# A change to a kernel

A Trainium2 kernel in raw Bass. Each change is traced through the code before it is run; then its result is given, and at the end why.

## The inputs

From the reference program:

~~~python
D_MODEL = 1024
BATCH = 1
SEQ = 256
DEPTH = 4
N_MIXERS = 3
N_MLA_LAYERS = (DEPTH + 2) // 3
N_SWA_LAYERS = (DEPTH + 1) // 3
N_FOX_LAYERS = DEPTH // 3
BLOCK = 128
NEG_INF = -1e30
RMS_EPS = 1e-6
LN_EPS = 1e-5
DEEPNORM_ALPHA = (2 * DEPTH) ** 0.25
DEEPNORM_BETA = (8 * DEPTH) ** -0.25
MLA_HEADS = 16
MLA_NOPE_DIM = 64
MLA_ROPE_DIM = 32
MLA_V_DIM = 64
MLA_Q_RANK = 384
MLA_KV_RANK = 256
ROPE_THETA = 10000.0
MLA_WIDTH = MLA_HEADS * MLA_V_DIM
MLA_IN = MLA_Q_RANK + MLA_KV_RANK + MLA_ROPE_DIM + MLA_WIDTH
SWA_Q_HEADS = 16
SWA_KV_HEADS = 4
SWA_GROUP = SWA_Q_HEADS // SWA_KV_HEADS
SWA_HEAD_DIM = 64
WINDOW = 128
SWA_WIDTH = SWA_Q_HEADS * SWA_HEAD_DIM
SWA_KV_WIDTH = SWA_KV_HEADS * SWA_HEAD_DIM
SWA_IN = 2 * SWA_WIDTH + 2 * SWA_KV_WIDTH
FOX_HEADS = 16
FOX_HEAD_DIM = 64
FOX_WIDTH = FOX_HEADS * FOX_HEAD_DIM
FOX_IN = 4 * FOX_WIDTH + FOX_HEADS
DEPTH_2 = 1
POOL_WINDOWS = (2, 4, 8, 16)
POOL_GROUPS = len(POOL_WINDOWS)
POOL_WIDTH = D_MODEL // 2
EPS = 1e-6
def setup_inputs(seed=0):
    out = dict(first_inputs(seed))
    for name, value in second_inputs(seed + 1).items():
        if name != "x":
            out[name + "_2"] = value
    return out
def setup_inputs(seed=0):
    import zlib
    import numpy as np
    out = dict(_drawn_inputs(seed))
    spreads = {}
    factors = {'mla_q_norm': 8.0,
     'mla_kv_norm': 8.0,
     'swa_sinks': 8.0,
     'b_ada_2': 4.449,
     'norm_mix_g_2': 8.0,
     'pool_scale_2': 3.227,
     'norm_ffn_g_2': 23.878,
     'norm_final_g_2': 7.813}
    for name, (base, spread) in spreads.items():
        noise = np.random.default_rng([zlib.crc32(name.encode()), seed]).standard_normal(out[name].shape)
        drawn = base * np.exp(spread * noise) if base else spread * noise
        out[name] = jnp.asarray(drawn.astype(out[name].dtype))
    for name, factor in factors.items():
        out[name] = (out[name] * factor).astype(out[name].dtype)
    return out
~~~

## The kernel

This version passes the check below. Parts that the changes do not touch are left out, as marked.

~~~python
import concourse.bass as bass
import numpy as np
from concourse import mybir
from contextlib import ExitStack
F32 = mybir.dt.float32
F32R = mybir.dt.float32r
U32 = mybir.dt.uint32
ALU = mybir.AluOpType
ACT = mybir.ActivationFunctionType
AX = mybir.AxisListType
P = 128
S = 256
B = S // P
D = 1024
KD = D // P
DEPTH = 4
# ... lines 17 to 20 left out
HEADS = 16
HD = 64
Q_RANK, KV_RANK, ROPE = 384, 256, 32
MLA_DK = HD + ROPE
MLA_IN = Q_RANK + KV_RANK + ROPE + D
LATENT = Q_RANK + KV_RANK
MLA_GATE = LATENT + ROPE
SWA_KV = 4
SWA_GROUP = HEADS // SWA_KV
WINDOW = 128
MOBA_HEADS = 8
AW = MOBA_HEADS * HD
ROT = HD // 4
POOL_WINDOWS = (2, 4, 8, 16)
PG = len(POOL_WINDOWS)
# ... lines 36 to 40 left out
COLS = 512
CK = 4
CHUNK = CK * COLS
PIECE = CHUNK // 2
PACE = 15
PK = CK // 2
# ... lines 47 to 52 stand in the diff
KEPT = [("ident", P), ("iota", NKEYS), ("zeros", P)]
TABLES = KEPT + [("causal", 384), ("band", 384), ("dist", 384), ("tri", P), ("ones", P),
# ... lines 55 to 61 left out
def tables():
    i = np.arange(P)[:, None]
    j = np.arange(P)[None, :]
    own = np.where(j <= i, 0.0, NEG)
# ... lines 66 to 80 left out
def forget_rows():
    rows = np.zeros((P, 2, S), np.float32)
# ... lines 83 to 94 left out
class Unit:
    def __init__(self, plan, kind, dst, how, ktiles=KD, cols=COLS, pieces=0, k0=0, col0=0, tiles=4, width=P, pair=None):
        self.kind, self.dst, self.how = kind, dst, how
        self.ktiles, self.cols, self.pieces, self.k0, self.col0 = ktiles, cols, pieces, k0, col0
        self.tiles, self.width = tiles, width
        self.n = len(plan)
        self.pair = self.n % PAIRS if pair is None else pair
        last = plan[-1].count if plan else {"act": 0, "dve": 0}
        self.count = dict(last)
        self.pieces_done = (plan[-1].pieces_done if plan else 0) + pieces
        self.fulls = (plan[-1].fulls if plan else 0) + (pieces == 0)
        self.part_count = []
        for engine, _ in how:
            engines = ("act", "dve") if engine == "both" else (engine,)
            for e in engines:
                self.count[e] += 1
            self.part_count.append({e: self.count[e] for e in engines})
        plan.append(self)
COPY2 = [("act", "copy"), ("dve", "copy")]
SILU2 = [("act", "silu"), ("act", "silu")]
# ... lines 115 to 121 stand in the diff
            return ctx.enter_context(nc.sbuf_tensor(name, shape, dt))
        def sem(name):
            return ctx.enter_context(nc.semaphore(name))
# ... lines 125 to 140 left out
        sink_exp = sb("sink_exp", [P, 4, 2])
        sink = sb("sink", [P, HEADS])
# ... lines 143 to 148 stand in the diff
        forget = sb("forget", [P, B, HEADS])
        forget_t = sb("forget_t", [P, 3, B, HEADS])
        cum = sb("cum", [P, B, HEADS])
        banks = ctx.enter_context(nc.psum_tensor("banks", [P, 8, COLS], F32))
# ... lines 153 to 159 left out
        def cut(at, *dims):
            n = int(np.prod(dims))
            v = arena[:, at:at + n]
            if len(dims) == 1:
                return v
            names = "abc"[:len(dims)]
            spec = {names[k]: dims[k] for k in range(1, len(dims))}
            return v.rearrange(f"p ({' '.join(names)}) -> p {' '.join(names)}", **spec)
        def bank_of(unit, part):
            return banks[:, 2 * unit.pair + part, :]
        ident = const("ident")
        x_tok = cut(X_TOK, B, D)
        ln_gb = cut(28928, 2, D)
        gain = cut(31232, D)
        mla = dict(h=cut(0, B, MLA_IN), q=cut(3392, B, HEADS * MLA_DK), kv=cut(6464, B, HEADS * 2 * HD),
                   k=cut(10560, B, HEADS * MLA_DK), qT=cut(13632, HEADS, S), kT=cut(17728, HEADS, S),
                   o=cut(10560, B, D), tmp=cut(27200, 4, HEADS, 16), g=cut(28224, LATENT))
# ... lines 177 to 186 stand in the diff
                    cand=cut(24576, PEER_HEADS, TOPK * TOPK), eq=cut(26624, PEER_HEADS, TOPK * TOPK))
        top = [scratch[:, 512 * n:512 * (n + 1)] for n in range(3)]
# ... lines 189 to 197 left out
        backT, x_end, gate2, final_gain, y_end = cut(0, KD, S), cut(2048, B, D), cut(4096, D), cut(5120, D), cut(6144, B, D)
        hidden = arena[:, :].rearrange("p (n t) -> p n t", t=S)
        plan = []
# ... lines 201 to 213 left out
        def feature_units(dst, tiles, how=COPY2):
            return [Unit(plan, "feature", [dst[:, t:t + 2], dst[:, t + 2:t + 4]], how, pieces=4) for t in range(0, tiles, 4)]
# ... lines 216 to 221 stand in the diff
            L = dict(kind=kind, l=l)
            L["xT"] = split_turn_units(KD)
            if kind == "mla":
                L["w_in"] = token_units(mla["h"], MLA_IN)
                L["cT"] = split_turn_units(5)
                L["q_up"] = token_units(mla["q"], HEADS * MLA_DK, ktiles=3, pieces=2)
# ... lines 228 to 238 stand in the diff
                L["q"] = feature_units(attn["qT"], KD)
                L["k"] = feature_units(attn["kT"], KD)
                L["v"] = token_units(attn["v"], D)
# ... lines 242 to 253 stand in the diff
        M["k"] = token_units(moba["k"], AW)
# ... lines 255 to 273 left out
        x_loaded, tables_loaded, ln_loaded, norm_loaded = sem("x_loaded"), sem("tables_loaded"), sem("ln_loaded"), sem("norm_loaded")
        spilled, keys_loaded, end_loaded = sem("spilled"), sem("keys_loaded"), sem("end_loaded")
        piece_hi, piece_lo, hidden_hi, hidden_lo = sem("piece_hi"), sem("piece_lo"), sem("hidden_hi"), sem("hidden_lo")
        fox_loaded, moba_loaded, g2_loaded, aug_loaded = sem("fox_loaded"), sem("moba_loaded"), sem("g2_loaded"), sem("aug_loaded")
        chunk_landed = [sem(f"chunk_landed{s}") for s in range(RAW)]
        piece_used, unit_full = sem("piece_used"), sem("unit_full")
        evac_act, evac_dve = sem("evac_act"), sem("evac_dve")
        x_ready = sem("x_ready")
        ln_used = sem("ln_used")
        dve_order, act_order = sem("dve_order"), sem("act_order")
        var_ready, dev_ready = sem("var_ready"), sem("dev_ready")
        squares_ready, latent_ready, gate_silu = sem("squares_ready"), sem("latent_ready"), sem("gate_silu")
        q_roped, k_built = sem("q_roped"), sem("k_built")
        scores_full, scores_taken, max_ready = sem("scores_full"), sem("scores_taken"), sem("max_ready")
# ... lines 288 to 293 stand in the diff
        a_taken = sem("a_taken")
        wf_split = sem("wf_split")
        key_matched = sem("key_matched")
        hot_ready, g_full, g_taken = sem("hot_ready"), sem("g_full"), sem("g_taken")
        v_full, back_copied, back_full, rms_ready, stored = sem("v_full"), sem("back_copied"), sem("back_full"), sem("rms_ready"), sem("stored")
        pool_dma = sem("pool_dma")
        evac_sem = {"act": evac_act, "dve": evac_dve}
        def wait_full(eng, unit):
            if unit.pieces:
                eng.wait_ge(piece_used, unit.pieces_done)
            else:
                eng.wait_ge(unit_full, unit.fulls)
        def wait_put(eng, units):
            for e in ("act", "dve"):
                counts = [part[e] for u in units for part in u.part_count if e in part]
                if counts:
                    eng.wait_ge(evac_sem[e], max(counts))
# ... lines 311 to 314 left out
        HALF = NKEYS // 2
# ... lines 316 to 331 left out
        def _(pool):
            def load(dst, src, signal):
# ... lines 334 to 369 stand in the diff
            piece = [0]
            def bank_free(unit):
                if unit.n >= PAIRS and unit.pair < PAIRS:
                    wait_put(pe, [plan[unit.n - PAIRS]])
            def take_piece():
                pe.wait_ge(piece_lo, piece[0] + 1)
                s = piece[0] % RING
                return [w[:, s].rearrange("p (k n) -> p k n", n=COLS) for w in (w_hi, w_lo)]
            def drop_piece(mm):
                piece[0] += 1
                mm.then_inc(piece_used, 1)
            def parts_product(out, stationary, moving, first, last, **k):
                pe.matmul(out, stationary[0], moving[0], start=first, stop=False, **k)
                pe.matmul(out, stationary[0], moving[1], start=False, stop=False, **k)
                return pe.matmul(out, stationary[1], moving[0], start=False, stop=last, **k)
            def project(unit):
# ... lines 386 to 388 left out
                for _ in range(unit.pieces):
                    w = take_piece()
                    for kt in range(min(PK, unit.ktiles - k)):
                        first, last = k == 0, k == unit.ktiles - 1
                        a = unit.k0 + k
                        if unit.kind == "token":
                            for b in range(B):
                                mm = parts_product(two[b][:, 0:unit.cols], [x[:, a, b * P:(b + 1) * P] for x in (xT_hi, xT_lo)],
                                                   [x[:, kt, 0:unit.cols] for x in w], first, last)
                        elif unit.kind == "feature":
                            for t in range(4):
                                mm = parts_product(two[t // 2][:, (t % 2) * S:(t % 2 + 1) * S],
                                                   [x[:, kt, t * P:(t + 1) * P] for x in w], [xT_hi[:, a], xT_lo[:, a]],
                                                   first and t % 2 == 0, last, skip_group_check=True)
                        else:
                            for t in range(2):
                                mm = parts_product(two[0][:, t * S:(t + 1) * S], [x[:, kt, t * P:(t + 1) * P] for x in w],
                                                   [xT_hi[:, a], xT_lo[:, a]], first and t == 0, last, skip_group_check=True)
                            for b in range(B):
                                mm = parts_product(two[1][:, b * 256:(b + 1) * 256],
# ... lines 409 to 412 left out
            def turn(unit, src):
                bank_free(unit)
                for t in range(unit.tiles):
                    for b in range(B):
                        c = (unit.col0 + t) * unit.width
                        mm = pe.transpose(bank_of(unit, t // 2)[0:unit.width, (t % 2) * S + b * P:(t % 2) * S + (b + 1) * P],
# ... lines 419 to 425 stand in the diff
                    if g >= 2:
                        pe.wait_ge(scores_taken, g - 1)
                    bank = banks[:, 4 + g % 2]
                    qh, kh = q(h), k(h)
                    if fox:
                        pe.wait_ge(aug_ready, h + 1)
                    for cols, qb, n in (((0, P), 0, P), ((P, 3 * P), 1, 2 * P)):
                        mm = pe.matmul(bank[:, cols[0]:cols[1]], qh[:, qb * P:(qb + 1) * P], kh[:, 0:n],
                                       start=(qb == 0), stop=not fox, skip_group_check=True)
                        if fox:
                            r = HD * (h % 2)
                            mm = pe.matmul(bank[:, cols[0]:cols[1]], attn["aug"][r:r + 48, h % 2, qb * P:(qb + 1) * P],
                                           aug[r:r + 48, 1, 0:n], start=False, stop=True, skip_group_check=True)
                    mm.then_inc(scores_full, 1)
                def turn_probs(h):
                    g = g0 + h
                    pe.wait_ge(probs_ready, g + 1)
                    if g >= 1:
                        pe.wait_ge(probsT_ready, g)
                    for c in range(3):
                        mm = pe.transpose(banks[:, 6, c * P:(c + 1) * P], probs[:, g % 2, c * P:(c + 1) * P], ident)
                    mm.then_inc(probsT_full, 1)
                def outputs(h):
                    g = g0 + h
                    pe.wait_ge(probsT_ready, g + 1)
                    if g >= 1:
                        pe.wait_ge(out_taken, g)
                    o = banks[:, 7, 0:2 * HD]
                    pt = probsT[:, g % 2]
                    pe.matmul(o[:, 0:HD], pt[:, 0:P], v(h, 0), start=True, stop=True, skip_group_check=True)
                    pe.matmul(o[:, HD:2 * HD], pt[:, P:2 * P], v(h, 0), start=False, stop=False, skip_group_check=True)
                    pe.matmul(o[:, HD:2 * HD], pt[:, 2 * P:3 * P], v(h, 1), start=False, stop=True,
                              skip_group_check=True).then_inc(out_full, 1)
# ... lines 459 to 469 stand in the diff
                l = L["l"]
# ... lines 471 to 475 left out
                if L["kind"] == "mla":
# ... lines 477 to 488 left out
                    for u in L["kT"]:
# ... lines 490 to 496 stand in the diff
                        project(u)
                    wait_put(pe, L["q"] + L["kv"])
                    def half(h):
                        return HD * (h // SWA_GROUP % 2)
# ... lines 501 to 507 stand in the diff
                    unit = L["f"][0]
                    bank_free(unit)
                    for b in range(B):
                        for k in range(KD):
                            mm = parts_product(bank_of(unit, 0)[:, b * HEADS:(b + 1) * HEADS],
                                               [x[:, k, b * P:(b + 1) * P] for x in (xT_hi, xT_lo)], [wf_hi[:, k], wf_lo[:, k]],
                                               k == 0 and b == 0, k == KD - 1, skip_group_check=True)
                    mm.then_inc(unit_full, 1)
# ... lines 516 to 528 left out
                    for b in range(B):
                        mm = pe.transpose(bank_of(unit, 0)[0:HEADS, b * P:(b + 1) * P], cum[:, b], ident)
                    mm.then_inc(unit_full, 1)
# ... lines 532 to 538 stand in the diff
                    turn(u, o)
# ... lines 540 to 555 stand in the diff
            wait_put(pe, M["hT"])
            for u in M["u"] + M["q"] + M["k"] + M["v"] + M["gates"]:
# ... lines 558 to 563 stand in the diff
                    mm = pe.matmul(bank_of(unit, g // 2)[:, (g % 2) * S:(g % 2 + 1) * S], moba["u"][:, b, g * P:(g + 1) * P],
                                   moba["bands"][:, b, g], start=(g % 2 == 0 and b == 0), stop=(b == B - 1), skip_group_check=True)
            mm.then_inc(unit_full, 1)
# ... lines 567 to 569 left out
            for g in range(PG):
                mm = pe.matmul(bank_of(unit, g // 2)[:, (g % 2) * S:(g % 2 + 1) * S], moba["pw"][:, g], moba["diffT"][:, g],
                               start=(g % 2 == 0), stop=True, skip_group_check=True)
            mm.then_inc(unit_full, 1)
# ... lines 574 to 583 left out
            pe.wait_ge(out_taken, heads_done[0])
# ... lines 585 to 622 left out
            def gates(m, s):
# ... lines 624 to 628 left out
                mm.then_inc(g_full, 1)
            def second_table(j, s):
# ... lines 631 to 636 left out
                mm.then_inc(piece_used, 1)
# ... lines 638 to 642 left out
            pe.wait_ge(out_taken, heads_done[0])
# ... lines 644 to 663 left out
            for b in range(B):
                for d in range(KD):
                    mm = pe.transpose(banks[:, 4 + 2 * b + d // 4, (d % 4) * P:(d % 4 + 1) * P],
                                      backT[:, d, b * P:(b + 1) * P], ident)
                mm.then_inc(back_full, 1)
        @block.scalar
        def _(act):
            order = [0]
            def link(ins):
                order[0] += 1
                ins.then_inc(act_order, 1)
                act.wait_ge(act_order, order[0])
            done = [0]
# ... lines 677 to 690 stand in the diff
                    if engine == "dve":
                        continue
                    wait_full(act, unit)
                    dst = unit.dst[part]
# ... lines 695 to 700 stand in the diff
                        ins.then_inc(evac_act, 1)
                        continue
                    n = int(np.prod(dst.shape[1:]))
                    src = bank_of(unit, part)[0:dst.shape[0], 0:n]
                    if len(dst.shape) == 3:
                        src = src.rearrange("p (a n) -> p a n", a=dst.shape[1])
# ... lines 707 to 714 stand in the diff
                        act.wait_ge(max_ready, g + 1)
                        if g >= 2:
                            act.wait_ge(probsT_full, g - 1)
                        if g >= 4:
                            act.wait_ge(out_taken, g - 3)
                        if kind == "swa":
                            act.activation(sink_exp[:, g % 4], neg_max[:, g % 4], ACT.Exp, bias=sink[:, i:i + 1])
                        for b, (lo, hi) in enumerate(((0, P), (P, 3 * P))):
                            ins = act.activation(probs[:, g % 2, lo:hi], s_sb[:, g % 2, lo:hi], ACT.Exp,
                                                 bias=neg_max[:, g % 4, b:b + 1], accum_out=row_sum[:, g % 4, b:b + 1])
                        ins.then_inc(probs_ready, 1)
                    if i >= 1:
                        g = g0 + i - 1
                        act.wait_ge(probsT_full, g + 1)
# ... lines 729 to 739 stand in the diff
                    evacuate(u)
                if L["kind"] == "mla":
# ... lines 742 to 749 left out
                    act.activation(small[:, 14:16], small[:, 10:12], ACT.Sqrt, bias=small[:, 5:6],
                                   scale=1.0 / KV_RANK).then_inc(squares_ready, 1)
                    act.activation(mla["h"][:, :, MLA_GATE:], mla["h"][:, :, MLA_GATE:], ACT.Silu).then_inc(gate_silu, 1)
# ... lines 753 to 758 left out
                else:
                    act.wait_ge(f_abs, 1)
                    link(act.activation(forget_t[:, 2], forget_t[:, 1], ACT.Exp, scale=-1.0))
# ... lines 762 to 776 stand in the diff
                    if b == 0:
                        link(ins)
                link(ins)
                act.activation(small[:, 0:B], small[:, 8:8 + B], ACT.Sqrt, bias=small[:, 5:6], scale=1.0 / D).then_inc(dev_ready, 1)
            act.wait_ge(x_ready, DEPTH)
# ... lines 782 to 787 left out
            act.wait_ge(x_ready, DEPTH + 1)
# ... lines 789 to 798 left out
            def refill(j, s, pieces, rows):
                act.wait_ge(piece_used, FIRST_V + j + s + 1)
                if pieces:
                    split_piece(FIRST_V + j + RING, s)
# ... lines 803 to 809 stand in the diff
            for b in range(B):
# ... lines 811 to 833 left out
            act.wait_ge(x_ready, DEPTH + 2)
            for b in range(B):
                link(act.activation(y_end[:, b], x_end[:, b], ACT.Square, accum_out=small[:, 8 + b:9 + b]))
            act.activation(small[:, 0:B], small[:, 8:8 + B], ACT.Sqrt, bias=small[:, 5:6], scale=1.0 / D).then_inc(dev_ready, 1)
        @block.vector
        def _(dve):
            order = [0]
            def link(ins):
                order[0] += 1
                ins.then_inc(dve_order, 1)
                dve.wait_ge(dve_order, order[0])
# ... lines 845 to 849 left out
            done = [0]
            def split_rest(s):
                dve.tensor_tensor(w_lo[:, s], raw[:, s // 2, (s % 2) * PIECE:(s % 2 + 1) * PIECE], w_hi[:, s].bitcast(F32),
                                  ALU.subtract).then_inc(piece_lo, 1)
            def split_next():
# ... lines 855 to 863 stand in the diff
                    if engine == "act":
# ... lines 865 to 868 left out
                    if engine == "both":
                        dve.wait_ge(evac_act, unit.part_count[part]["act"])
                        lo, hi = dst
                        if how == "split":
# ... lines 873 to 878 stand in the diff
                                                               in1=xT_hi[:, lo + t].bitcast(F32), op0=ALU.mult, op1=ALU.subtract)
# ... lines 880 to 894 left out
                    elif how == "residual":
                        ins = dve.scalar_tensor_tensor(out=dst, in0=dst, scalar=ALPHA, in1=src, op0=ALU.mult, op1=ALU.add)
# ... lines 897 to 902 stand in the diff
                        ins = dve.tensor_tensor(dst, src, moba["gates"][:, part, c:c + COLS], ALU.mult)
                    elif how == "gate_attn":
# ... lines 905 to 907 left out
                        ins = dve.tensor_tensor(dst, dst, gated[:, 0], ALU.add)
                    elif how == "gate1":
                        dve.wait_ge(evac_dve, unit.part_count[part]["dve"] - 1)
                        link(dve.tensor_tensor(gated[:, 0], src, moba["mod"][:, 2, unit.col0:unit.col0 + COLS], ALU.mult))
# ... lines 912 to 920 stand in the diff
                    if kind == "fox":
# ... lines 922 to 934 left out
                    ins = dve.scalar_tensor_tensor(out=s_sb[:, g % 2], in0=banks[:, 4 + g % 2, 0:384], scalar=scale, in1=bias,
# ... lines 936 to 944 left out
                def normalise(h):
# ... lines 946 to 952 left out
                    for b in range(B):
# ... lines 954 to 956 left out
                        else:
                            ins = dve.scalar_tensor_tensor(out=o[:, b, h * HD:(h + 1) * HD], in0=src, scalar=r[:, b:b + 1],
                                                           in1=gate[:, b, h * HD:(h + 1) * HD], op0=ALU.mult, op1=ALU.mult)
                    ins.then_inc(out_taken, 1)
                for i in range(heads + 2):
                    if i < heads:
# ... lines 963 to 968 stand in the diff
                note(dve.tensor_tensor(tmp[1], x2, sin, ALU.mult))
                note(dve.tensor_tensor(tmp[2], x2, cos, ALU.mult))
                link(dve.tensor_tensor(tmp[3], x1, sin, ALU.mult))
                note(dve.tensor_tensor(x1, tmp[0], tmp[1], ALU.subtract))
                ins = dve.tensor_tensor(x2, tmp[2], tmp[3], ALU.add)
# ... lines 974 to 981 left out
            def layer_norm(l):
                settle()
                wait_put(dve, layers[l]["out"])
# ... lines 985 to 992 left out
                dve.wait_ge(ln_loaded, 16 * (l + 1))
# ... lines 994 to 997 left out
                for b in range(B):
                    ins = dve.scalar_tensor_tensor(out=x_tok[:, b], in0=x_tok[:, b], scalar=small[:, 2 + b:3 + b],
# ... lines 1000 to 1002 left out
                dve.sem_inc(ln_used, 1)
                dve.sem_inc(x_ready, 1)
            def modulate(h, gain, scale, shift):
# ... lines 1006 to 1011 left out
                for b in range(B):
                    ins = dve.tensor_tensor(h[:, b], h[:, b], shift, ALU.add)
# ... lines 1014 to 1019 stand in the diff
            link(dve.tensor_copy(wf_hi[:, :, :], wf[:, :, :]))
            dve.tensor_tensor(wf_lo[:, :, :], wf[:, :, :], wf_hi[:, :, :].bitcast(F32), ALU.subtract).then_inc(wf_split, 1)
            for L in layers:
# ... lines 1023 to 1025 left out
                if L["kind"] == "mla":
# ... lines 1027 to 1053 left out
                    for b in range(B):
                        kh = mla["k"][:, b].rearrange("p (h d) -> p h d", d=MLA_DK)
                        kv = mla["kv"][:, b].rearrange("p (h d) -> p h d", d=2 * HD)
                        note(dve.tensor_copy(kh[:, :, 0:HD], kv[:, :, 0:HD]))
                        note(dve.tensor_copy(kh[:, :, HD:], mla["h"][:, b, LATENT:MLA_GATE].unsqueeze(1).broadcast_to([P, HEADS, ROPE])))
                    settle()
                    dve.sem_inc(k_built, 1)
# ... lines 1061 to 1072 stand in the diff
                    note(dve.tensor_scalar(forget_t[:, 0], forget[:, :, :], 0.0, None, ALU.min))
                    link(dve.tensor_scalar(forget_t[:, 1], forget[:, :, :], -1.0, None, ALU.mult))
# ... lines 1075 to 1078 left out
                    dve.tensor_tensor(forget[:, :, :], forget_t[:, 0], forget_t[:, 2], ALU.subtract).then_inc(f_log, 1)
                    evacuate(L["cum"][0])
# ... lines 1081 to 1097 stand in the diff
                evacuate(u)
            for name, signal in (("q", q_roped), ("k", k_built)):
# ... lines 1100 to 1118 left out
            wait_put(dve, M["attn"])
# ... lines 1120 to 1124 left out
            dve.wait_ge(g2_loaded, 32)
            modulate(peer["h"], gain, moba["mod"][:, 4], moba["mod"][:, 3])
# ... lines 1127 to 1133 stand in the diff
                while paced[0] >= PACE and done[0] < FIRST_U + RING + HALF:
                    paced[0] -= PACE
# ... lines 1136 to 1261 left out
            dve.wait_ge(end_loaded, 48)
# ... lines 1263 to 1272 left out
def lay_out(a):
    chunks = []
    def product(w, tiles=KD, cols=None):
        n = w.shape[1]
        for c in range(0, n, COLS):
            for k in range(0, tiles, CK):
                piece = np.zeros((P, CK, COLS), np.float32)
                part = w[k * P:min(k + CK, tiles) * P, c:c + COLS]
                piece[:, 0:part.shape[0] // P, 0:part.shape[1]] = part.reshape(-1, P, part.shape[1]).transpose(1, 0, 2)
                chunks.append(piece)
# ... lines 1283 to 1305 stand in the diff
    product(a["w_out_2"][0])
# ... lines 1307 to 1310 left out
def kernel(**inputs):
# ... lines 1312 to 1314 left out
    arrays = {
# ... lines 1316 to 1321 left out
        "sinks_in": a["swa_sinks"].reshape(HEADS),
# ... lines 1323 to 1329 stand in the diff
        "keys_in": a["peer_sub_keys_2"][0].reshape(2 * PEER_HEADS, NKEYS, P).transpose(2, 0, 1).reshape(P, -1),
# ... lines 1331 to 1333 left out
    nc = bacc.Bacc("TRN2", target_bir_lowering=False, num_devices=1)
# ... lines 1335 to 1341 stand in the diff
~~~

## The check

Each version is built for the chip and then run in the instruction-level simulator with its race detector on. The run must end, and the outputs must be finite and agree with the reference within bounds. A version can fail by a data race, a semaphore race, a deadlock, NaN or inf, wrong values, a read of memory that it has not written, or a refusal by the build. The simulator fills memory that was never written with NaN and refuses most reads of bytes that still belong to an earlier tile. The race detector takes semaphore waits and drains, with what follows from them, as order. Queue order serves between TensorE's matmuls and transposes, except in the row-tile case below; on another engine it does not order a compute instruction's write after an earlier compute instruction's read, whatever the distance. It also counts as data races, when nothing orders them, two engines on one PSUM bank and 32-partition quadrant, reads included; two matmuls from different row tiles of one tiling mode into one bank and quadrant; and two Pool instructions in which different Q7 cores both read or both write the same 16 partitions, the cores being counted from each operand's start partition. A wait on an engine's compute instruction covers its earlier compute instructions. Most reads of SBUF or PSUM bytes last written under another tensor's name are refused, padding included.

## Change 1, to the kernel above

~~~diff
--- before.py
+++ after.py
@@ -47,6 +47,7 @@
 RAW = 2
 RING = 4
 PAIRS = 2
+ADA_UNITS = 6 * D // COLS // DEPTH
 ARENA = NKEYS * S
 X_TOK = 22528
 REST = X_TOK + B * D
@@ -115,7 +116,7 @@
 SPLIT2 = [("both", "split"), ("both", "split")]
 SIGM2 = [("act", "sigmoid"), ("act", "sigmoid")]
 def build(nc, x_in, stream, table_in, bands_in, ln_in, mla_norm_in, sinks_in, wf_in, bf_in, c_in, bada_in, g2_in,
-          pool_w_in, pool_scale_in, aug_in, keys_in, x_spill, gate_spill, out):
+          pool_w_in, pool_scale_in, aug_in, keys_in, x_spill, mod_rows, out):
     n_chunks = stream.shape[0]
     with ExitStack() as ctx:
         def sb(name, shape, dt=F32):
@@ -143,6 +144,7 @@
         wf = sb("wf", [P, KD, HEADS])
         wf_hi = sb("wf_hi", [P, KD, HEADS], F32R)
         wf_lo = sb("wf_lo", [P, KD, HEADS], F32R)
+        c_col = sb("c_col", [P, KD])
         c_hi = sb("c_hi", [P, KD], F32R)
         c_lo = sb("c_lo", [P, KD], F32R)
         bf = sb("bf", [P, HEADS])
@@ -177,10 +179,11 @@
         attn = dict(qT=cut(0, KD, S), kT=cut(2048, KD, S), v=cut(4096, B, D), gate=cut(6144, B, D),
                     o=cut(8192, B, D), bias=cut(12288, 2, 384), aug=cut(13056, 2, S))
         aug = cut(13568, 2, S)
+        mod_row = cut(26112, 2, COLS)
         moba = dict(mod=cut(0, 6, D), h=cut(6144, B, D), u=cut(8192, B, AW), q=cut(9216, B, AW), k=cut(10240, B, AW),
                     v=cut(11264, B, AW), gates=cut(12288, B, 2 * D), qT=cut(16384, 4, S), kT=cut(17408, 4, S),
                     o=cut(18432, B, AW), diffT=cut(20480, PG, S), m=cut(6144, B, D), pw=cut(26112, PG, P),
-                    tmp=cut(27136, 4, MOBA_HEADS, 8), ps=cut(27392, PG), c=cut(27400, KD), cs=cut(27408, KD),
+                    tmp=cut(27136, 4, MOBA_HEADS, 8), ps=cut(27392, PG),
                     bands=cut(29184, B, PG, S))
         peer = dict(h=cut(6144, B, D), qT=cut(8192, 2 * PEER_HEADS, S), keys=cut(12288, 2 * PEER_HEADS * NKEYS),
                     scores=cut(28672, B, 2 * PEER_HEADS, NKEYS), pick=cut(22528, B, 3, HK),
@@ -216,6 +219,9 @@
         def residual_units():
             return [Unit(plan, "token", [x_tok[:, b, c:c + COLS] for b in range(B)],
                          [("dve", "residual")] * 2, pieces=4) for c in range(0, D, COLS)]
+        def ada_units(l):
+            return [Unit(plan, "own", [mod_row[0:1, n % 2]], [("dve", "add")], pieces=KD // PK)
+                    for n in range(ADA_UNITS * l, ADA_UNITS * (l + 1))]
         layers = []
         for l in range(DEPTH):
             kind = ("mla", "swa", "fox")[l % 3]
@@ -228,11 +234,13 @@
                 L["kv_up"] = token_units(mla["kv"], 2 * D, ktiles=2, pieces=1, k0=3)
                 L["qT"] = turn_units(mla["qT"], HEADS, MLA_DK)
                 L["kT"] = turn_units(mla["kT"], HEADS, MLA_DK)
+                L["ada"] = ada_units(l)
                 L["oT"] = split_turn_units(KD)
             elif kind == "swa":
                 L["q"] = feature_units(attn["qT"], KD)
                 L["kv"] = [Unit(plan, "mixed", [attn["kT"][:, 0:2], attn["v"][:, :, 0:256]], COPY2, pieces=4)]
                 L["gate"] = token_units(attn["gate"], D, SILU2)
+                L["ada"] = ada_units(l)
                 L["oT"] = split_turn_units(KD)
             else:
                 L["f"] = [Unit(plan, "own", [forget[:, :, :]], [("dve", "add_bias")])]
@@ -242,12 +250,11 @@
                 L["gate"] = token_units(attn["gate"], D, SILU2)
                 L["cum"] = [Unit(plan, "own", [cum[:, :, :]], [("dve", "copy")])]
                 L["cumT"] = [Unit(plan, "own", [None], [("dve", "cumT")])]
+                L["ada"] = ada_units(l)
                 L["oT"] = split_turn_units(KD)
             L["out"] = residual_units()
             layers.append(L)
         M = dict(kind="moba", l=DEPTH)
-        M["ada"] = [Unit(plan, "own", [moba["mod"][:, s, c * COLS:(c + 1) * COLS]], [("dve", "add")], pieces=4)
-                    for s in range(6) for c in range(2)]
         M["hT"] = split_turn_units(KD)
         M["u"] = token_units(moba["u"], AW)
         M["q"] = token_units(moba["q"], AW)
@@ -288,6 +295,8 @@
         probs_ready, probsT_full, probsT_ready = sem("probs_ready"), sem("probsT_full"), sem("probsT_ready")
         out_full, out_taken = sem("out_full"), sem("out_taken")
         f_abs, f_exp, f_log, aug_ready, aug_used = sem("f_abs"), sem("f_exp"), sem("f_log"), sem("aug_ready"), sem("aug_used")
+        c_loaded, mod_stored, mod_loaded = sem("c_loaded"), sem("mod_stored"), sem("mod_loaded")
+        bada_loaded = [sem(f"bada_loaded{s}") for s in range(2)]
         c_silu, c_rep, h_ready, merged_ready = sem("c_silu"), sem("c_rep"), sem("h_ready"), sem("merged_ready")
         eps_ready = sem("eps_ready")
         shifted_ready, exp_ready, pick_ready = sem("shifted_ready"), sem("exp_ready"), sem("pick_ready")
@@ -334,36 +343,48 @@
                 pool.dma_start(dst, src).then_inc(signal, 16)
             def rows(src):
                 return src.partition_broadcast(P)
+            load(c_col[:, :], c_in, c_loaded)
             load(mla["g"], rows(mla_norm_in[0]), norm_loaded)
             load(ln_gb.rearrange("p a n -> p (a n)"), rows(ln_in[0]), ln_loaded)
             load(sink[:, :], rows(sinks_in), fox_loaded)
             load(wf[:, :, :], wf_in, fox_loaded)
             load(bf[:, :], rows(bf_in), fox_loaded)
-            for l in range(1, DEPTH):
-                pool.wait_ge(ln_used, l)
-                load(ln_gb.rearrange("p a n -> p (a n)"), rows(ln_in[l]), ln_loaded)
-                if l == 1:
+            def load_bias(n):
+                load(mod_row[0:1, n % 2], bada_in[:, n * COLS:(n + 1) * COLS], bada_loaded[n % 2])
+            for n in range(2):
+                load_bias(n)
+            for l in range(DEPTH):
+                for i, u in enumerate(layers[l]["ada"]):
+                    n = ADA_UNITS * l + i
+                    wait_put(pool, [u])
+                    pool.dma_start(mod_rows[:, n * COLS:(n + 1) * COLS], mod_row[0:1, n % 2]).then_inc(mod_stored, 16)
+                    pool.wait_ge(mod_stored, 16 * (n + 1))
+                    if n + 2 < ADA_UNITS * DEPTH:
+                        load_bias(n + 2)
+                if l < DEPTH - 1:
+                    pool.wait_ge(ln_used, l + 1)
+                    load(ln_gb.rearrange("p a n -> p (a n)"), rows(ln_in[l + 1]), ln_loaded)
+                if l == 0:
                     load(aug.rearrange("p a n -> p (a n)"), aug_in, aug_loaded)
-                if l == 3:
+                if l == DEPTH - 2:
                     load(mla["g"], rows(mla_norm_in[1]), norm_loaded)
-            pool.wait_ge(ln_used, DEPTH)
-            load(moba["mod"].rearrange("p a n -> p (a n)"), rows(bada_in), moba_loaded)
+            pool.wait_ge(out_taken, DEPTH * HEADS)
+            load(moba["mod"].rearrange("p a n -> p (a n)"), rows(mod_rows[0]), mod_loaded)
+            load(gain, rows(g2_in[0]), g2_loaded)
             load(moba["pw"], pool_w_in, moba_loaded)
             load(moba["ps"], pool_scale_in, moba_loaded)
-            load(moba["c"], c_in, moba_loaded)
+            pool.wait_ge(ln_used, DEPTH)
             load(moba["bands"].rearrange("p a b n -> p (a b n)"), bands_in, moba_loaded)
-            load(gain, rows(g2_in[0]), g2_loaded)
             pool.wait_ge(h_ready, 1)
             load(gain, rows(g2_in[1]), g2_loaded)
             pool.wait_ge(merged_ready, 1)
             load(peer["keys"], keys_in, keys_loaded)
             pool.wait_ge(x_ready, DEPTH + 1)
             pool.dma_start(x_spill, x_tok).then_inc(spilled, 16)
-            pool.dma_start(gate_spill, moba["mod"][:, 5]).then_inc(spilled, 16)
-            pool.wait_ge(spilled, 32)
+            pool.wait_ge(spilled, 16)
             pool.wait_ge(piece_used, FIRST_V + HALF)
             load(x_end, x_spill, end_loaded)
-            load(gate2, gate_spill, end_loaded)
+            load(gate2, rows(mod_rows[0, 5 * D:]), end_loaded)
             load(final_gain, rows(g2_in[2]), end_loaded)
         @block.tensor
         def _(pe):
@@ -419,7 +440,16 @@
                                           src[:, b, c:c + unit.width], ident)
                 mm.then_inc(unit_full, 1)
             heads_done = [0]
-            def attention(heads, q, k, v, fox=False):
+            def ada_piece(units, i):
+                u, first = units[i // (KD // PK)], i % (KD // PK) * PK
+                if first == 0:
+                    bank_free(u)
+                w = take_piece()
+                for k in range(first, first + PK):
+                    mm = parts_product(bank_of(u, 0), [c[:, k:k + 1].broadcast_to([P, P]) for c in (c_hi, c_lo)],
+                                       [x[:, k % PK] for x in w], k == 0, k == KD - 1)
+                drop_piece(mm)
+            def attention(heads, q, k, v, fox=False, ada=()):
                 g0 = heads_done[0]
                 def scores(h):
                     g = g0 + h
@@ -459,11 +489,14 @@
                 for i in range(heads + 2):
                     if i < heads:
                         scores(i)
+                    if i < len(ada) * KD // PK:
+                        ada_piece(ada, i)
                     if 1 <= i <= heads:
                         turn_probs(i - 1)
                     if i >= 2:
                         outputs(i - 2)
                 heads_done[0] += heads
+            pe.wait_ge(c_rep, 1)
             pe.wait_ge(x_loaded, 16)
             pe.wait_ge(tables_loaded, 32)
             for L in layers:
@@ -490,7 +523,7 @@
                         turn(u, mla["k"])
                     wait_put(pe, L["qT"] + L["kT"])
                     attention(HEADS, lambda h: mla["qT"][0:MLA_DK, h], lambda h: mla["kT"][0:MLA_DK, h],
-                              lambda h, b: mla["kv"][:, b, 2 * HD * h + HD:2 * HD * (h + 1)])
+                              lambda h, b: mla["kv"][:, b, 2 * HD * h + HD:2 * HD * (h + 1)], ada=L["ada"])
                     o = mla["o"]
                 elif L["kind"] == "swa":
                     for u in L["q"] + L["kv"] + L["gate"]:
@@ -501,7 +534,7 @@
                     attention(HEADS,
                               lambda h: attn["qT"][half(h):half(h) + HD, h // 8 * 4 + h % 4],
                               lambda h: attn["kT"][half(h):half(h) + HD, h // 8],
-                              lambda h, b: attn["v"][:, b, HD * (h // SWA_GROUP):HD * (h // SWA_GROUP + 1)])
+                              lambda h, b: attn["v"][:, b, HD * (h // SWA_GROUP):HD * (h // SWA_GROUP + 1)], ada=L["ada"])
                     o = attn["o"]
                 else:
                     pe.wait_ge(wf_split, 1)
@@ -532,7 +565,7 @@
                     wait_put(pe, L["q"] + L["k"] + L["v"])
                     attention(HEADS, lambda h: attn["qT"][HD * (h % 2):HD * (h % 2 + 1), h // 2],
                               lambda h: attn["kT"][HD * (h % 2):HD * (h % 2 + 1), h // 2],
-                              lambda h, b: attn["v"][:, b, HD * h:HD * (h + 1)], fox=True)
+                              lambda h, b: attn["v"][:, b, HD * h:HD * (h + 1)], fox=True, ada=L["ada"])
                     o = attn["o"]
                 pe.wait_ge(out_taken, heads_done[0])
                 for u in L["oT"]:
@@ -540,16 +573,6 @@
                 wait_put(pe, L["oT"])
                 for u in L["out"]:
                     project(u)
-            pe.wait_ge(c_rep, 1)
-            for u in M["ada"]:
-                bank_free(u)
-                for k in range(KD):
-                    if k % PK == 0:
-                        w = take_piece()
-                    mm = parts_product(bank_of(u, 0), [c[:, k:k + 1].broadcast_to([P, P]) for c in (c_hi, c_lo)],
-                                       [x[:, k % PK] for x in w], k == 0, k == KD - 1)
-                    if k % PK == PK - 1:
-                        drop_piece(mm)
             pe.wait_ge(h_ready, 1)
             for u in M["hT"]:
                 turn(u, moba["h"])
@@ -558,6 +581,7 @@
                 project(u)
             unit = M["diffT"][0]
             bank_free(unit)
+            pe.wait_ge(moba_loaded, 48)
             wait_put(pe, M["u"])
             for g in range(PG):
                 for b in range(B):
@@ -677,14 +701,14 @@
             def split_piece(p, s):
                 act.wait_ge(chunk_landed[s // 2], 4 * p + 16)
                 act.activation(w_hi[:, s], raw[:, s // 2, (s % 2) * PIECE:(s % 2 + 1) * PIECE], ACT.Copy).then_inc(piece_hi, 1)
-            def split_ahead(unit):
-                while done[0] < unit.pieces_done + RING:
+            def split_ahead(pieces):
+                while done[0] < pieces + RING:
                     if done[0] >= RING:
                         act.wait_ge(piece_used, done[0] - RING + 1)
                     split_piece(done[0] // RING * RING, done[0] % RING)
                     done[0] += 1
             def evacuate(unit):
-                split_ahead(unit)
+                split_ahead(unit.pieces_done)
                 evacuate_only(unit)
             def evacuate_only(unit):
                 for part, (engine, how) in enumerate(unit.how):
@@ -695,6 +719,7 @@
                     if how == "split":
                         dst = xT_hi[:, dst[0]:dst[1]]
                     if how == "pool_scale":
+                        act.wait_ge(moba_loaded, 48)
                         for t in range(2):
                             ins = act.activation(xT_hi[:, dst[0] + t], bank_of(unit, part)[:, t * S:(t + 1) * S], ACT.Copy,
                                                  scale=moba["ps"][:, dst[0] + t:dst[0] + t + 1])
@@ -707,8 +732,9 @@
                     fn = {"copy": ACT.Copy, "split": ACT.Copy, "silu": ACT.Silu, "sigmoid": ACT.Sigmoid}[how]
                     act.activation(dst, src, fn).then_inc(evac_act, 1)
             heads_done = [0]
-            def attention(heads, kind):
+            def attention(heads, kind, ada=()):
                 g0 = heads_done[0]
+                before = ada[0].pieces_done - KD // PK if ada else 0
                 for i in range(heads + 1):
                     if i < heads:
                         g = g0 + i
@@ -729,11 +755,15 @@
                         if g >= 2:
                             act.wait_ge(out_full, g - 1)
                         act.activation(probsT[:, g % 2], banks[:, 6, 0:384], ACT.Copy).then_inc(probsT_ready, 1)
+                    if i < len(ada) * KD // PK:
+                        split_ahead(before + i + 1)
                 heads_done[0] += heads
             def deviation(n, scale, eps, src):
                 act.wait_ge(var_ready, n)
                 act.activation(small[:, 0:B], src, ACT.Sqrt, bias=small[:, eps:eps + 1], scale=scale).then_inc(dev_ready, 1)
             root = 0
+            act.wait_ge(c_loaded, 16)
+            act.activation(c_col[:, :], c_col[:, :], ACT.Silu).then_inc(c_silu, 1)
             act.wait_ge(eps_ready, 1)
             for L in layers:
                 for u in L["xT"]:
@@ -762,15 +792,11 @@
                     act.activation(forget_t[:, 2], forget_t[:, 2], ACT.Ln, bias=1.0).then_inc(f_exp, 1)
                     for u in L["q"] + L["k"] + L["v"] + L["gate"]:
                         evacuate(u)
-                attention(HEADS, L["kind"])
+                attention(HEADS, L["kind"], L["ada"])
                 for u in L["oT"] + L["out"]:
                     evacuate(u)
                 root += 1
                 deviation(root, 1.0, 4, mean_var[:, :, 1])
-            act.wait_ge(moba_loaded, 80)
-            act.activation(moba["cs"], moba["c"], ACT.Silu).then_inc(c_silu, 1)
-            for u in M["ada"]:
-                evacuate(u)
             def mean_square(x):
                 for b in range(B):
                     ins = act.activation(moba["h"][:, b], x[:, b], ACT.Square, accum_out=small[:, 8 + b:9 + b])
@@ -803,7 +829,7 @@
                 if rows:
                     split_hidden(j + RING, s)
             act.sem_inc(a_taken, RING)
-            act.wait_ge(spilled, 32)
+            act.wait_ge(spilled, 16)
             with act.Fori(0, HALF // RING) as i:
                 for s in range(RING):
                     gelu(RING * i, s)
@@ -855,9 +881,11 @@
                 dve.wait_ge(piece_hi, done[0] + 1)
                 split_rest(done[0] % RING)
                 done[0] += 1
+            def split_ahead(pieces):
+                while done[0] < pieces + RING:
+                    split_next()
             def evacuate(unit):
-                while done[0] < unit.pieces_done + RING:
-                    split_next()
+                split_ahead(unit.pieces_done)
                 evacuate_only(unit)
             def evacuate_only(unit):
                 for part, (engine, how) in enumerate(unit.how):
@@ -873,6 +901,7 @@
                             ins = dve.tensor_tensor(xT_lo[:, lo:hi], bank[:, 0:(hi - lo) * S].rearrange("p (a n) -> p a n", a=hi - lo),
                                                     xT_hi[:, lo:hi].bitcast(F32), ALU.subtract)
                         else:
+                            dve.wait_ge(moba_loaded, 48)
                             for t in range(2):
                                 ins = dve.scalar_tensor_tensor(out=xT_lo[:, lo + t], in0=bank[:, t * S:(t + 1) * S],
                                                                scalar=moba["ps"][:, lo + t:lo + t + 1],
@@ -897,6 +926,8 @@
                     elif how == "add_bias":
                         ins = dve.tensor_tensor(dst, src, bf[:, :].unsqueeze(1).broadcast_to([P, B, HEADS]), ALU.add)
                     elif how == "add":
+                        dve.wait_ge(bada_loaded[biases[0] % 2], 16 * (biases[0] // 2 + 1))
+                        biases[0] += 1
                         ins = dve.tensor_tensor(dst, src, dst, ALU.add)
                     elif how == "gate_pool":
                         c = unit.col0 * COLS
@@ -912,9 +943,11 @@
                         ins = dve.tensor_tensor(dst, dst, gated[:, 0], ALU.add)
                     ins.then_inc(evac_dve, 1)
             heads_done = [0]
+            biases = [0]
             gated = s_sb[:, :, :].rearrange("p a n -> p (a n)")[:, 0:COLS].unsqueeze(1)
-            def attention(heads, kind, scale, o, gate):
+            def attention(heads, kind, scale, o, gate, ada=()):
                 g0 = heads_done[0]
+                before = ada[0].pieces_done - KD // PK if ada else 0
                 def scale_mask(h):
                     g = g0 + h
                     bias = const("causal")
@@ -963,6 +996,10 @@
                         scale_mask(i)
                     if i >= 2:
                         normalise(i - 2)
+                    if i < len(ada) * KD // PK:
+                        split_ahead(before + i + 1)
+                        if i % (KD // PK) == KD // PK - 1:
+                            evacuate_only(ada[i // (KD // PK)])
                 heads_done[0] += heads
             def rotate(x1, x2, cos, sin, tmp, last):
                 note(dve.tensor_tensor(tmp[0], x1, cos, ALU.mult))
@@ -1014,6 +1051,9 @@
                 ins.then_inc(h_ready, 1)
             dve.memset(small[:, 4:5], LN_EPS)
             dve.memset(small[:, 5:6], RMS_EPS).then_inc(eps_ready, 1)
+            dve.wait_ge(c_silu, 1)
+            link(dve.tensor_copy(c_hi[:, :], c_col[:, :]))
+            dve.tensor_tensor(c_lo[:, :], c_col[:, :], c_hi[:, :].bitcast(F32), ALU.subtract).then_inc(c_rep, 1)
             dve.wait_ge(tables_loaded, 32)
             dve.wait_ge(fox_loaded, 48)
             note(dve.tensor_scalar(neg_sink[:, :], sink[:, :], -1.0, None, ALU.mult))
@@ -1061,12 +1101,12 @@
                     for u in L["qT"] + L["kT"]:
                         evacuate(u)
                     dve.wait_ge(gate_silu, l // 3 + 1)
-                    attention(HEADS, "mla", float(MLA_DK ** -0.5), mla["o"], mla["h"][:, :, MLA_GATE:])
+                    attention(HEADS, "mla", float(MLA_DK ** -0.5), mla["o"], mla["h"][:, :, MLA_GATE:], L["ada"])
                 elif L["kind"] == "swa":
                     for u in L["q"] + L["kv"] + L["gate"]:
                         evacuate(u)
                     wait_put(dve, L["gate"])
-                    attention(HEADS, "swa", HD ** -0.5, attn["o"], attn["gate"])
+                    attention(HEADS, "swa", HD ** -0.5, attn["o"], attn["gate"], L["ada"])
                 else:
                     evacuate(L["f"][0])
                     wait_put(dve, L["f"])
@@ -1081,17 +1121,11 @@
                     evacuate(L["cumT"][0])
                     wait_put(dve, L["cumT"] + L["gate"])
                     settle()
-                    attention(HEADS, "fox", HD ** -0.5, attn["o"], attn["gate"])
+                    attention(HEADS, "fox", HD ** -0.5, attn["o"], attn["gate"], L["ada"])
                 for u in L["oT"] + L["out"]:
                     evacuate(u)
                 layer_norm(l)
-            dve.wait_ge(c_silu, 1)
-            link(dve.tensor_copy(c_hi[:, :], moba["cs"]))
-            dve.tensor_tensor(c_lo[:, :], moba["cs"], c_hi[:, :].bitcast(F32), ALU.subtract).then_inc(c_rep, 1)
-            dve.wait_ge(moba_loaded, 80)
-            for u in M["ada"]:
-                evacuate(u)
-            wait_put(dve, M["ada"])
+            dve.wait_ge(mod_loaded, 16)
             dve.wait_ge(g2_loaded, 16)
             modulate(moba["h"], gain, moba["mod"][:, 1], moba["mod"][:, 0])
             for u in M["hT"] + M["u"] + M["q"] + M["k"] + M["v"] + M["gates"] + M["diffT"] + M["mixT"]:
@@ -1127,7 +1161,7 @@
             for u in E["hT"] + E["q"] + E["scores"]:
                 evacuate(u)
             wait_put(dve, E["scores"])
-            dve.wait_ge(spilled, 32)
+            dve.wait_ge(spilled, 16)
             paced = [0]
             def pace(ops):
                 paced[0] += ops
@@ -1283,23 +1317,28 @@
     def latent_up(w):
         for c in range(0, w.shape[1], 2 * COLS):
             chunks.append(w[:, c:c + 2 * COLS].reshape(2, P, 2, COLS).transpose(1, 2, 0, 3).reshape(P, CK, COLS))
+    def ada_weights(l):
+        n = ADA_UNITS * COLS
+        product(a["w_ada_2"][0][:, l * n:(l + 1) * n])
     def mla_weights(j):
         product(a["mla_w_in"][j])
         product(a["mla_w_q_up"][j], 3)
         latent_up(a["mla_w_kv_up"][j])
+        ada_weights(3 * j)
         product(a["mla_w_out"][j])
     mla_weights(0)
     w = a["swa_w_in"][0]
     heads = [8 * (i // 4) + 4 * f + i % 4 for i in range(8) for f in range(2)]
     product(w[:, 0:D].reshape(D, HEADS, HD)[:, heads].reshape(D, D))
     product(w[:, D:])
+    ada_weights(1)
     product(a["swa_w_out"][0])
     w = a["fox_w_in"][0]
     product(w[:, 0:3 * D])
     product(w[:, 3 * D + HEADS:])
+    ada_weights(2)
     product(a["fox_w_out"][0])
     mla_weights(1)
-    product(a["w_ada_2"][0])
     product(a["w_in_2"][0])
     product(a["w_branch_pool_2"][0], 4)
     product(a["w_branch_attn_2"][0], 4)
@@ -1323,7 +1362,7 @@
         "wf_in": a["fox_w_in"][0][:, 3 * D:3 * D + HEADS].reshape(KD, P, HEADS).transpose(1, 0, 2),
         "bf_in": a["fox_b_f"].reshape(HEADS),
         "c_in": a["c_2"].reshape(KD, P).T,
-        "bada_in": a["b_ada_2"].reshape(6 * D),
+        "bada_in": a["b_ada_2"].reshape(1, 6 * D),
         "g2_in": np.stack([a["norm_mix_g_2"][0], a["norm_ffn_g_2"][0], a["norm_final_g_2"]]),
         "pool_w_in": a["pool_w_2"][0].transpose(1, 0, 2),
         "aug_in": forget_rows(),
@@ -1335,7 +1374,7 @@
     args = {name: nc.dram_tensor(name, value.shape, F32, kind="ExternalInput").ap() for name, value in arrays.items()}
     out = nc.dram_tensor("out", (1, S, D), F32, kind="ExternalOutput").ap()
     x_spill = nc.dram_tensor("x_spill", (P, B, D), F32, kind="Internal").ap()
-    gate_spill = nc.dram_tensor("gate_spill", (P, D), F32, kind="Internal").ap()
-    build(nc, out=out[0], x_spill=x_spill, gate_spill=gate_spill, **args)
+    mod_rows = nc.dram_tensor("mod_rows", (1, 6 * D), F32, kind="Internal").ap()
+    build(nc, out=out[0], x_spill=x_spill, mod_rows=mod_rows, **args)
     result = run_bass_kernel_spmd(nc, [arrays], core_ids=[0])
     return result.results[0]["out"]
~~~

### Trace

1. The hunks in order.
- `ADA_UNITS = 6 * D // COLS // DEPTH` is 3. `gate_spill` becomes `mod_rows`, and `c_col` [P,8] is new.
- `mod_row = cut(26112, 2, COLS)` takes columns 26112..27136. `c` and `cs` leave `moba`.
- Three "own" units of 4 pieces go into each layer before `oT`, and `M["ada"]` goes.
- New semaphores are `c_loaded`, `mod_stored`, `mod_loaded` and `bada_loaded[2]`.
- Pool gets bias loads, row stores, a broadcast reload, earlier loads of `gain`/`pw`/`ps`, and `spilled` down to 16.
- PE gets `ada_piece` in attention, an earlier `c_rep` wait, and `moba_loaded` 48.
- ACT and DVE get `split_ahead` in attention, an early Silu and split of c, and 48-waits at the pool scale. DVE also gets the add with a bias wait.
- The stream order, `bada_in` as (1,6144) and the DRAM tensors change.

2. Piece order. `product` over 1536 columns gives 3 column blocks times 2 chunks, each chunk being two pieces: 12 per layer. `len(ada) * KD // PK` is 3*8//2 = 12, within 16 heads. In mla the stream has `latent_up`, `ada_weights`, then `w_out`; the plan has `kv_up`, `ada`, `oT`, `out`. The swa and fox orders agree also. `3 * j` gives slices 0 and 3, and the others take 1 and 2. All 48 pieces are consumed in column order.

3. Look-ahead. `before = ada[0].pieces_done - KD // PK` is the count before the first ada piece. On entry ACT and DVE have split `before + 4`. At i=0 both split to `before+5`; ACT needs `piece_used >= before+1`, from PE's `ada_piece(0)`. At i=11 the bound is `before+16`, exactly what `evacuate(oT)` would ask, so nothing is split twice.

4. Does this close a cycle? PE iteration i: `scores(i)` needs DVE's mask of i-2; `ada_piece(i)` needs `piece_lo` `before+i+1`, made at DVE iteration i-4 or before entry. `turn_probs(i-1)` needs ACT probs i-1. `outputs(i-2)` needs ACT's copy from iteration i-1 and DVE's normalise from iteration i-1. ACT's split at iteration i follows its wait for `turn_probs(i-1)`, which PE reaches in iteration i. DVE's split at i waits only for ACT's at i. At fox, `aug_ready` may come from DVE iteration i, which needs only PE iteration i-1 complete. Raw slots: ACT splitting `before+i+4` needs DVE splits from about three iterations earlier. No loop is left.

5. PSUM. Ada units use `unit.n % 2`, banks 0 or 2; attention uses 4 to 7. Unit 0 at i=0 and unit 1 at i=4 wait for the last two earlier units. Unit 2 at i=8 waits for unit 0, evacuated by DVE at i=3 after `piece_used` shows `ada_piece(3)`. The next `oT` waits for ada unit 1, and its successor for unit 2. The odd bank of a pair was freed when the ada unit on that pair waited. Before M there are 12 ada units in either version, so later pairs keep their numbers.

6. Bias slots. Pool loads n=0,1. DVE's nth add waits `bada_loaded[n%2]` for `16*(n//2+1)`: 16, 16, 32 for n=0,1,2, and 96 for n=11. Pool waits for the evacuation, stores, waits `16*(n+1)` on `mod_stored`, then loads n+2. That orders overwrite after both the DVE access and the DMA read. Each semaphore has one DMA in flight. The Trainium skill, "DMA: Bandwidth & Descriptors", says only the full count means landed; each wait uses full counts. Shapes are [1,512] on both sides. The DVE `src` slice is left out; ACT's printed one follows `dst.shape[0]`.

7. Is pool's serial order safe with `ln_used`? Layer l's stores come before `wait_ge(ln_used, l + 1)`. Layer l+1's first two biases were loaded in layer l, its third after its first store. DVE's norm of layer l+1 wants `ln_loaded`, issued before pool turns to layer l+1's stores. No crossing occurs. `aug` loads after `ln_used` 1 and the second `g` after 3, as in the old loop.

8. Who else holds columns 26112..27136 during layers? `x_tok` ends at 24576, mla `tmp` starts at 27200, `g` at 28224. If tables begin at `REST` = 24576, the shown mask ones take 1408 columns, to 25984; the rest of the list and its placement are left out. `pw` at 26112 was loaded before moba attention in the passing version, which leaves room for small rotary tables but does not prove it for mla-only ones. This remains unproved.

9. Early reload. `wait_ge(out_taken, DEPTH * HEADS)` is 64, the end of layer 3's attention. `mod` covers 0..6144, over mla `h` (0..3392) and `q` (3392..6464). DVE read the gate in `normalise`, which `out_taken` follows; PE's transposes and ACT's Silu precede it through `unit_full` and `gate_silu`. `o` at 10560 is outside. `pw` overlaps `mod_row`, whose last store was waited for at 192. `ps` at 27392 lies in mla `tmp`, last used in rotation before attention. `gain` at 31232 lies above `ln_gb`'s end, 30976; no printed layer buffer is there. `bands` at 29184 overlaps `ln_gb`, so the `ln_used` wait stays ahead of it.

10. DRAM. Every `mod_rows` write completed before `load(moba["mod"]...)` on the same pool, by `mod_stored`. `rows(mod_rows[0, 5*D:])` for `gate2` follows too and supplies the sixth vector that was spilled.

11. Removed waits. `moba_loaded` now counts `pw`, `ps`, `bands`: 48. PE waits before the first `bands` matmul, ACT and DVE before `ps`. `mod` is read by DVE after `mod_loaded` 16. `spilled` is 16 for one DMA in the pool, ACT and DVE waits. `xT` rewrites at `hT` come after `unit_full`, which covers PE's earlier projections.

12. The c path: pool load, `c_loaded`, in-place Silu, `c_silu`, linked DVE copy, subtract, `c_rep`, PE. Each step is waited for. `biases` is bound before any call of the closure. That "add" is used by no other unit cannot be seen in the left-out units.

13. Weighing: no fault is established. The riskiest new access is the reload of `moba["mod"]` over layer 3's `h` and `q`, closed by `pool.wait_ge(out_taken, DEPTH * HEADS)`; the placement of `mod_row` beside unseen tables is the main residual doubt. The forecast is a pass.

Verdict before the run: it passes the check (chance of passing: 82 in 100).

### Result

The version passed the check.

## Why change 1 passed

A near version failed with a semaphore race:

~~~text
SemaphoreRace: DVE (I-8136) waits for semaphore $146 bada_loaded >= 16, which can be met by Pool (I-97) (incremented it to 16) and also by Pool (I-98) (incremented it to 32): on hardware the wait may pass after either.
~~~

From that version to this one:

~~~diff
--- before.py
+++ after.py
@@ -296,5 +296,6 @@
         out_full, out_taken = sem("out_full"), sem("out_taken")
         f_abs, f_exp, f_log, aug_ready, aug_used = sem("f_abs"), sem("f_exp"), sem("f_log"), sem("aug_ready"), sem("aug_used")
-        c_loaded, bada_loaded, mod_stored, mod_loaded = sem("c_loaded"), sem("bada_loaded"), sem("mod_stored"), sem("mod_loaded")
+        c_loaded, mod_stored, mod_loaded = sem("c_loaded"), sem("mod_stored"), sem("mod_loaded")
+        bada_loaded = [sem(f"bada_loaded{s}") for s in range(2)]
         c_silu, c_rep, h_ready, merged_ready = sem("c_silu"), sem("c_rep"), sem("h_ready"), sem("merged_ready")
         eps_ready = sem("eps_ready")
@@ -350,5 +351,5 @@
             load(bf[:, :], rows(bf_in), fox_loaded)
             def load_bias(n):
-                load(mod_row[0:1, n % 2], bada_in[:, n * COLS:(n + 1) * COLS], bada_loaded)
+                load(mod_row[0:1, n % 2], bada_in[:, n * COLS:(n + 1) * COLS], bada_loaded[n % 2])
             for n in range(2):
                 load_bias(n)
@@ -926,6 +927,6 @@
                         ins = dve.tensor_tensor(dst, src, bf[:, :].unsqueeze(1).broadcast_to([P, B, HEADS]), ALU.add)
                     elif how == "add":
+                        dve.wait_ge(bada_loaded[biases[0] % 2], 16 * (biases[0] // 2 + 1))
                         biases[0] += 1
-                        dve.wait_ge(bada_loaded, 16 * biases[0])
                         ins = dve.tensor_tensor(dst, src, dst, ALU.add)
                     elif how == "gate_pool":
~~~

The easiest place to break was the pair of bias loads that open together. `for n in range(2): load_bias(n)` puts two DMAs in flight with no wait between them.

In the near version both incremented one `bada_loaded`. The first "add" waited for 16, which Pool (I-97) meets by raising it to 16 and Pool (I-98) by raising it to 32. That is the message's semaphore race. The rule comes from the message and also from the skill page on DMA: two DMAs in flight sharing one semaphore can fill the count before the first has fully landed, so the page gives each slot in flight its own.

In this version `load(..., bada_loaded[n % 2])` gives each row slot its own semaphore. DVE waits `bada_loaded[biases[0] % 2]` for `16 * (biases[0] // 2 + 1)`: 16 and 16 for the first two biases, 32 for the third. A slot's next load follows `wait_put(pool, [u])` and `pool.wait_ge(mod_stored, 16 * (n + 1))`. The evacuation of unit n itself follows DVE's wait for load n, so each slot's semaphore never has two loads open.

On a chip the shared count could have let the add read a bias row not yet landed.

The trace in hindsight. The forecast was right. Step 6 decided it: it counted the waits 16, 16, 32 and 96 and noted one DMA in flight per semaphore.

Step 8 holds where it says "the mask ones take 1408 columns, to 25984": `causal`, `band`, `dist`, `tri` and `ones` take 3*384 + 2*128 = 1408, and 24576 + 1408 is 25984, so the sum holds; only the placement is a guess. Step 5 is false where it says "Before M there are 12 ada units in either version": the earlier version had its 12 inside M, as `M["ada"]`. Both versions have 12 ahead of `M["hT"]`, so the pairs from there on do keep their numbers.

Step 8 rested on left-out table lines, and steps 6 and 12 left the DVE `src` slice and other uses of "add" open. The pass settles for the simulator that no table read was spoiled and that those left-out lines fit.

To carry over. When a change prefetches into two slots by DMA, check that each slot in flight has its own semaphore and that the consumer's wait counts only that slot's loads, or that every increment a wait does not count is ordered after that wait or after the increments it counts.
